# A change to a kernel

A Trainium2 kernel in raw Bass for eight cores. Each change is traced through the code before it is run; then its result is given, and at the end why.

## The inputs

From the reference program:

~~~python
D_MODEL = 1024
BATCH = 8
SEQ = 2048
DEPTH = 1
CHUNK = 64
Q_BLOCK = 128
N_MEM = 256
N_DIFF_HEADS = 4
DIFF_V_DIM = D_MODEL // 2 // N_DIFF_HEADS
DIFF_QK_DIM = DIFF_V_DIM // 2
N_FOX_HEADS = 4
FOX_HEAD_DIM = D_MODEL // 2 // N_FOX_HEADS
N_CROSS_HEADS = 4
CROSS_HEAD_DIM = D_MODEL // N_CROSS_HEADS
N_BUCKETS = 32
MAX_DISTANCE = 128
N_GROUPS = 4
EXPERTS_PER_GROUP = 4
N_EXPERTS = N_GROUPS * EXPERTS_PER_GROUP
TOP_K_IN_GROUP = 2
D_EXPERT = D_MODEL // 2
FORGET_BIAS_INIT = 2.0
EPS = 1e-6
NEG_INF = -1e30
DIFF_WIDTH = N_DIFF_HEADS * DIFF_V_DIM
FOX_WIDTH = N_FOX_HEADS * FOX_HEAD_DIM
MIX_WIDTH = DIFF_WIDTH + FOX_WIDTH
COL_SIZES = [
    N_DIFF_HEADS * 2 * DIFF_QK_DIM,
    N_DIFF_HEADS * 2 * DIFF_QK_DIM,
    DIFF_WIDTH,
    FOX_WIDTH,
    FOX_WIDTH,
    FOX_WIDTH,
    N_FOX_HEADS,
]
IN_COLS = sum(COL_SIZES)
SPLITS = [int(v) for v in np.cumsum(COL_SIZES)[:-1]]
def setup_inputs(seed: int = 0) -> dict:
    key = jax.random.key(seed)
    ks = iter(jax.random.split(key, 48))
    L, D = DEPTH, D_MODEL
    def nrm(shape, scale):
        return scale * jax.random.normal(next(ks), shape, jnp.float32)
    def gain(shape):
        return 1.0 + nrm(shape, 0.02)
    return {
        "x": nrm((BATCH, SEQ, D), 1.0),
        "mem": nrm((BATCH, N_MEM, D), 1.0),
        "rel_bias": nrm((N_BUCKETS, N_DIFF_HEADS), 0.5),
        "norm_mix_g": gain((L, D)),
        "w_in": nrm((L, D, IN_COLS), D ** -0.5),
        "b_forget": FORGET_BIAS_INIT + nrm((L, N_FOX_HEADS), 0.1),
        "diff_q_norm_g": gain((L, DIFF_QK_DIM)),
        "diff_k_norm_g": gain((L, DIFF_QK_DIM)),
        "diff_lambda_q1": nrm((L, DIFF_QK_DIM), 0.1),
        "diff_lambda_k1": nrm((L, DIFF_QK_DIM), 0.1),
        "diff_lambda_q2": nrm((L, DIFF_QK_DIM), 0.1),
        "diff_lambda_k2": nrm((L, DIFF_QK_DIM), 0.1),
        "diff_subln_g": gain((L, DIFF_V_DIM)),
        "fox_q_norm_g": gain((L, FOX_HEAD_DIM)),
        "fox_k_norm_g": gain((L, FOX_HEAD_DIM)),
        "fox_out_norm_g": gain((L, FOX_HEAD_DIM)),
        "w_out": nrm((L, MIX_WIDTH, D), MIX_WIDTH ** -0.5),
        "norm_cross_g": gain((L, D)),
        "norm_mem_g": gain((L, D)),
        "w_cq": nrm((L, D, D), D ** -0.5),
        "w_ckv": nrm((L, D, 2 * D), D ** -0.5),
        "cross_q_norm_g": gain((L, CROSS_HEAD_DIM)),
        "cross_k_norm_g": gain((L, CROSS_HEAD_DIM)),
        "w_co": nrm((L, D, D), D ** -0.5),
        "norm_ffn_g": gain((L, D)),
        "w_group_router": nrm((L, D, N_GROUPS), D ** -0.5),
        "b_group_router": nrm((L, N_GROUPS), 0.01),
        "w_expert_router": nrm((L, D, N_EXPERTS), D ** -0.5),
        "b_expert_router": nrm((L, N_EXPERTS), 0.01),
        "w_exp_gate": nrm((L, N_EXPERTS, D, D_EXPERT), D ** -0.5),
        "w_exp_up": nrm((L, N_EXPERTS, D, D_EXPERT), D ** -0.5),
        "w_exp_down": nrm((L, N_EXPERTS, D_EXPERT, D), D_EXPERT ** -0.5),
    }
~~~

## The kernel

This version passes the check below. Parts that the changes do not touch are left out, as marked.

~~~python
import math
from contextlib import ExitStack
import numpy as np
import concourse.bass as bass
import concourse.mybir as mybir
from concourse.bass_utils import run_bass_kernel_spmd
F32 = mybir.dt.float32
BF16 = mybir.dt.bfloat16
AF = mybir.ActivationFunctionType
ALU = mybir.AluOpType
AX = mybir.AxisListType
S = 2048
D = 1024
NT = 16
# ... lines 15 to 24 left out
    def at(self, *event, by=1):
        self.count += by
        self.table[event] = self.count
        return self.sem
    def no(self, *event):
        if self.counted is None:
            return 0
        return self.counted[self.name][event]
    def all(self):
        if self.counted is None:
            return 0
        return max(self.counted[self.name].values())
# ... lines 37 to 40 left out
    def wait_ge(self, signal, value):
        if value > self.passed.get(signal.name, 0):
            self.passed[signal.name] = value
            self.e.wait_ge(signal.sem, value)
def _t5_bucket_np(rel):
# ... lines 46 to 49 left out
    nf = np.maximum(n, 1).astype(np.float32)
    large = max_exact + (np.log(nf / np.float32(max_exact)) / np.float32(math.log(128 / max_exact))
                         * np.float32(nb - max_exact)).astype(np.int32)
    large = np.minimum(large, nb - 1)
    return ret + np.where(n < max_exact, n, large)
B_ID, B_BLK, B_ONE, B_STRI, B_IOTA, B_MF, B_MD = (128 * i for i in range(7))
F_TRI, F_ONE = 0, 128
P_PP, P_LAM, P_BF, P_RT, P_C15, P_GAIN, P_RB = 0, 10, 266, 270, 290, 294, 550
# ... lines 58 to 65 stand in the diff
    ones = np.ones((128, 128), dtype=np.float32)
    half = np.concatenate([(p == f), ((p // 64) == (f // 64)), ones, (p < f), f * ones, np.where(p <= f, 0.0, NEG),
                           np.where((p >= 64) & (f < 64), NEG, 0.0)], axis=1).astype(np.float32)
    full = np.concatenate([(p <= f), ones], axis=1).astype(np.float32)
    line = np.zeros((32, 384), dtype=np.float32)
    line[_t5_bucket_np((127 - np.arange(384)).astype(np.int32)), np.arange(384)] = 1.0
    return half, full, line
def _make_route_consts():
# ... lines 74 to 82 stand in the diff
    c[:, R_P + 1:R_P + 2] = p + 1
    return c
def moe_tiles():
    return [(slot * PER + pos, slot) for pos in range(PER) for slot in range(NSLOT) if slot * PER + pos < NTILE - 1]
# ... lines 87 to 94 left out
def start_walk():
# ... lines 96 to 108 left out
    def values(k):
        return [("mV", k, 0), ("mV", k, 1)]
    chunks = sum([head(f) for f in range(12)], []) + memory(0) + head(12) + head(13) + memory(1) + head(14) + values(0) + head(15) + values(1)
    after = {2: [("gate", 1)], 4: [("biasT",)], 8: [("split",)], 12: [("turnk", 0)], 14: [("turnk", 1)], 16: [("turnq", 0)], 18: [("turnq", 1)]}
    last = None
    for n, st in enumerate(chunks):
# ... lines 115 to 117 left out
        last = st if st[0] != "mV" else None
# ... lines 119 to 143 left out
def query_walk():
    walk = []
    for n in range(NT + 6):
        if n < NT:
            walk.append(("res", n, 0))
        late = n >= NT
# ... lines 150 to 174 left out
def build_program(counted=None):
    nc = bass.Bass("TRN2", target_bir_lowering=False)
    def din(name, shape):
        return nc.dram_tensor(name, list(shape), F32, kind="ExternalInput").ap()
# ... lines 179 to 191 left out
    full_d = din("full", [128, 256])
    line_d = din("line", [32, 384])
    par_d = din("par", [128, P_W])
    rcst_d = din("rcst", [128, R_W])
# ... lines 196 to 212 stand in the diff
    hss = sb("hss", [128, 16])
    fl = sb("fl", [128, 16, 4])
    cumL = sb("cumL", [128, 16, 4])
    wrt = sb("wrt", [128, 8, 20], BF16)
    wfb = sb("wfb", [128, 32], BF16)
# ... lines 218 to 224 stand in the diff
    bta = sb("bt", [128, 2048], BF16)
    eta = sb("et", [128, 4096], BF16)
    aux = sb("aux", [128, 8192], BF16)
    kTc = sb("kTc", [128, 4, 2, 256], BF16)
    vc = sb("vc", [128, 2, 4, 256], BF16)
# ... lines 230 to 235 stand in the diff
    pp = par[:, P_PP:P_PP + 10]
    lamw = par[:, P_LAM:P_LAM + 256].rearrange("p (k n) -> p k n", n=64)
    gfree = [par[:, P_GAIN + 128 * i:P_GAIN + 128 * (i + 1)] for i in range(2)]
# ... lines 239 to 258 left out
    rbB = rsa[0:32, 0:512].rearrange("p (h n) -> p h n", n=128)
# ... lines 260 to 263 left out
    xres = big[:, 0:32768].bitcast(F32).rearrange("p (t n) -> p t n", n=D)
# ... lines 265 to 269 left out
    line_ps = [ps[2][:, 0:384], ps[3][:, 0:384], ps[5][:, 0:384], ps[4][:, 128:512]]
# ... lines 271 to 282 left out
    yb = [h2flat[:, 12288:14336].bitcast(F32), h2flat[:, 14336:16384].bitcast(F32), kflat.bitcast(F32)]
    NY = len(yb)
    xrow = [aux[:, 1024 * i:1024 * (i + 1)] for i in range(4)]
    hrow = ET + [vflat[:, 0:1024], vflat[:, 1024:2048]]
# ... lines 287 to 292 stand in the diff
    M12 = kflat.bitcast(F32)[:, 0:512].rearrange("p (k t e) -> p k t e", k=2, t=16)
    prod = kflat.bitcast(F32)[:, 512:1024]
    maskb = vflat[:, 0:272]
    cmpb = vflat.bitcast(F32)[:, 256:1024]
    RT = rsb[0]
    RU = rsb[1]
    B1 = mflat[:, 12288:16384].rearrange("p (i b) -> p i b", b=128)
    V1 = h2flat[:, 12288:12288 + 3072].rearrange("p (i a) -> p i a", a=2 * NTILE)
    A1 = bta[:, 0:1536].rearrange("p (i a) -> p i a", a=NTILE)
    signals = []
    def signal(name):
        s = Signal(nc, name, counted)
        signals.append(s)
        return s
    got_half = signal("got_half")
    got_full = signal("got_full")
    got_par = signal("got_par")
    got_rcst = signal("got_rcst")
# ... lines 311 to 361 left out
    route_v = signal("route_v")
    route_a = signal("route_a")
# ... lines 364 to 377 left out
    tail_added = signal("tail_added")
# ... lines 379 to 387 left out
    row_stored = [signal(f"row_stored{i}") for i in range(4)]
    got_gu = [signal(f"got_gu{i}") for i in range(4)]
# ... lines 390 to 395 stand in the diff
    p_use = numbered(start, ("V", "A", "mA", "mV"))
    p_back = {k: st for st, k in p_use.items()}
    q_use = numbered(start, ("A", "mA"))
# ... lines 399 to 416 left out
    def norm_src(stage, t):
        return xst[norm_no[stage, t] % 4] if stage < 2 else xres[:, t, :]
    def heads(p):
        return PAIRS[p] if p < FOX else PAIRS[p][:1]
    out_third = [2, 0]
    tiles = moe_tiles()
# ... lines 423 to 431 stand in the diff
    ed, same = RU[:, 176:176 + NTILE], RU[:, 224:224 + NTILE]
    empty, where = RU[:, 272:272 + NTILE], RU[:, 320:320 + NTILE]
    tileb, rowb = RU[:, 416:432].bitcast(BF16), RU[:, 432:448].bitcast(BF16)
    def sp_program(sp):
        e = sp.e
        def load_rows(stage, t):
# ... lines 438 to 441 left out
            e.dma_start(out=xst[n % 4], in_=src[t * 128:(t + 1) * 128, :]).then_inc(got_x[n % 4].at(stage, t, by=16), 16)
# ... lines 443 to 450 left out
        e.dma_start(out=bt_d.rearrange("(p r) -> p r", r=1536), in_=btl.rearrange("p h v -> p (h v)")).then_inc(line_stored.at(by=16), 16)
# ... lines 452 to 454 left out
        for h in range(4):
            e.dma_start(out=BTf[:, h, :],
                        in_=bt_d[127:127 + 128 * 1535].rearrange("(p r) -> p r", r=1535)[:, 384 * h:384 * h + 256]).then_inc(got_bias.at(h, by=16), 16)
# ... lines 458 to 464 stand in the diff
        for p in range(6):
            sp.wait_ge(score_mm, score_mm.no(p, len(STEPS) - 1))
            if p == 5:
                load_gain(3)
            for H in heads(p):
                for t in (H, H + 8):
                    e.dma_start(out=xres[:, t, :], in_=x_d[t * 128:(t + 1) * 128, :]).then_inc(got_xres[t].at(by=16), 16)
        for t in range(NT):
            sp.wait_ge(row_scaled, row_scaled.no(3, t))
            e.dma_start(out=h_d[t * 128:(t + 1) * 128, :], in_=xrow[t % 4]).then_inc(row_stored[t % 4].at(t, by=16), 16)
# ... lines 475 to 481 stand in the diff
        def load_f(f):
            if f >= 12:
                po.wait_ge(proj_mm, proj_mm.no("A", f - 12, 3))
            e.dma_start(out=wslot[f % 12], in_=wqk_d[f]).then_inc(got_f[f % 12].at(f, by=16), 16)
        def load_third(k, src, what):
            e.dma_start(out=wring[k], in_=src).then_inc(got_third[k].at(*what, by=16), 16)
        def convert(n):
            ex, k = divmod(n, 3)
            dst = wgu_d[ex * 128:(ex + 1) * 128, k * 4096:(k + 1) * 4096] if k < 2 else wdn_d[ex * 128:(ex + 1) * 128, :]
            e.dma_start(out=dst, in_=w_exp_d[ex][:, k * 4096:(k + 1) * 4096]).then_inc(converted.at(n, by=16), 16)
        e.dma_start(out=half[:], in_=half_d[:, :]).then_inc(got_half.at(by=16), 16)
# ... lines 493 to 534 left out
        for st in walk:
            if st[0] == "AV":
                pace = st
            elif st[0] == "convert":
                po.wait_ge(value_mm, value_mm.no(pace[1], pace[2]))
                convert(st[1])
                if pace[1] == FOX and got_cq[2].count == 0:
                    for h in range(2, 4):
                        e.dma_start(out=wcq[h], in_=w_cq_d[h]).then_inc(got_cq[h].at(by=16), 16)
        for st in qwalk:
            if st[0] == "res":
                pace = st
            elif st[0] == "convert":
                po.wait_ge(res_mm, res_mm.no(0, pace[1], pace[2]))
                convert(st[1])
        po.wait_ge(res_mm, res_mm.no(0, NT - 1, 1))
        for hf in range(2):
# ... lines 552 to 558 stand in the diff
                                 bounds_check=last_weight, oob_is_err=False).then_inc(got_gu[slot].at(i, by=16), 16)
        def load_dn(i):
            a, slot = tiles[i]
            e.indirect_dma_start(out=wdn[slot], out_offset=None, in_=wdn_d, in_offset=bass.IndirectOffsetOnAxis(ap=idxw[:, a:a + 1], axis=0),
                                 bounds_check=last_weight, oob_is_err=False).then_inc(got_dn[slot].at(i, by=16), 16)
        def gather(i):
            a, _ = tiles[i]
            if i >= NH:
                po.wait_ge(rows_turned, rows_turned.no(i - NH))
            e.indirect_dma_start(out=hrow[i % NH], out_offset=None, in_=h_d, in_offset=bass.IndirectOffsetOnAxis(ap=idxt[:, a:a + 1], axis=0),
                                 bounds_check=last_token, oob_is_err=False).then_inc(got_rows[i % NH].at(i, by=16), 16)
        po.wait_ge(row_turned, row_turned.all())
        po.wait_ge(row_ss, row_ss.all())
        for k in range(4):
            e.memset(hrow[k], 0.0).then_inc(rows_zeroed.at(k), 1)
        po.wait_ge(converted, converted.all())
        po.wait_ge(res_mm, res_mm.all())
        for k in range(4):
            po.wait_ge(row_stored[k], row_stored[k].all())
        po.wait_ge(route_mm, route_mm.all())
        po.wait_ge(route_v, route_v.no("idxw"))
# ... lines 580 to 586 stand in the diff
        load_dn(1)
        load_gu(2)
        for k in (4, 5):
            e.memset(hrow[k], 0.0).then_inc(rows_zeroed.at(k), 1)
        load_dn(2)
        po.wait_ge(rows_zeroed, rows_zeroed.all())
# ... lines 593 to 596 left out
        for i, (a, slot) in enumerate(tiles):
            if i >= 1 and i - 1 + NH < n_sent:
                gather(i - 1 + NH)
            if i + NSLOT < n_sent:
                po.wait_ge(gu_mm, gu_mm.no(i, 1))
                load_gu(i + NSLOT)
# ... lines 603 to 608 stand in the diff
        for t in range(NT):
# ... lines 610 to 618 stand in the diff
            n = norm_no[stage, t]
            b = n % 2
            pe.wait_ge(row_scaled, row_scaled.no(stage, t))
# ... lines 622 to 641 left out
        for st in start:
            if st[0] == "row":
                turn(st[1], st[2])
            elif st[0] == "bias":
# ... lines 646 to 652 stand in the diff
                pe.wait_ge(got_wf, got_wf.all())
                pe.wait_ge(col_stored, col_stored.no(0, t))
                for c in range(8):
# ... lines 656 to 738 left out
        for st in walk:
            if st[0] == "S":
# ... lines 741 to 748 left out
                dst = psS[k % 2]
                keys, cols = slice(j * 128, (j + 1) * 128), slice(i0 * 128, i0 * 128 + ncol)
                if p >= FOX:
                    near = max(0, min(nb, 2 - (i0 - j)))
                    for c in range(2):
                        rows = slice(64 * c, 64 * c + 64)
# ... lines 755 to 882 left out
        pe.wait_ge(route_v, route_v.no("mask"))
        e.matmul(ps[1][:, 0:272], lhsT=stri, rhs=maskb, start=True, stop=False)
        for t in range(NT):
# ... lines 886 to 892 stand in the diff
                pe.wait_ge(route_v, route_v.no("B", 1))
            i = e.matmul(ps[2][:, 0:2 * NTILE], lhsT=B1[:, k, :], rhs=V1[:, k, :], start=(k == 0), stop=(k == 31))
# ... lines 895 to 904 left out
        for i in range(n_sent + 1):
            if i < n_sent:
                a, slot = tiles[i]
# ... lines 908 to 927 left out
            if i >= 1:
                slot = tiles[i - 1][1]
# ... lines 930 to 942 left out
    def act_program(ac):
        e = ac.e
        def rows(stage, t):
# ... lines 946 to 955 left out
            e.activation(out=root, in_=total, func=AF.Ln, scale=1.0 / D, bias=EPS).then_inc(row_rstd.at("ln", stage, t), 1)
            ac.wait_ge(row_rstd, row_rstd.no("ln", stage, t))
            e.activation(out=root, in_=root, func=AF.Exp, scale=-0.5).then_inc(row_rstd.at(stage, t), 1)
# ... lines 959 to 967 stand in the diff
            if st[0] == "row":
                if ahead:
                    rows(*ahead.pop(0))
# ... lines 971 to 973 left out
            elif st[0] == "V":
                _, t, hf = st
                ac.wait_ge(proj_mm, proj_mm.no(*st))
                e.activation(out=vaug[:, t, 4 * hf:4 * hf + 4, 0:128], in_=ps[p_use[st] % 4].rearrange("p (h n) -> p h n", n=128),
                             func=AF.Copy).then_inc(v_out.at(t, hf), 1)
# ... lines 979 to 1047 left out
        for st in cwalk:
# ... lines 1049 to 1055 left out
            elif st[0] == "AV":
# ... lines 1057 to 1062 left out
                ac.wait_ge(cv_recip, cv_recip.no("ln", tg, h))
                e.activation(out=rsb[u % 2], in_=rsb[u % 2], func=AF.Exp, scale=-1.0).then_inc(cv_recip.at(tg, h), 1)
        for t in range(NT):
# ... lines 1066 to 1075 stand in the diff
                ac.wait_ge(gu_mm, gu_mm.no(i - 2, 1))
            e.activation(out=xTb[i % 2], in_=psb[6].rearrange("p (c n) -> p c n", n=128), func=AF.Copy).then_inc(xT_done.at(i), 1)
        ac.wait_ge(route_v, route_v.all())
# ... lines 1079 to 1095 left out
    def dve_program(dv):
# ... lines 1097 to 1115 left out
            e.tensor_copy(out=rbB, in_=par[0:32, P_RB:P_RB + 4].unsqueeze(2).broadcast_to([32, 4, 128])).then_inc(made_lam.at("rbB"), 1)
# ... lines 1117 to 1120 left out
                e.tensor_tensor(out=lamw[:, 2 * k, :], in0=lamw[:, 2 * k, :], in1=lamw[:, 2 * k + 1, :], op=ALU.mult).then_inc(made_lam.at("prod", k), 1)
# ... lines 1122 to 1133 left out
                    e.tensor_tensor(out=cumL[:], in0=cumL[:], in1=k4[:, :, :, r], op=ALU.subtract).then_inc(aug_set.at("rest", r), 1)
# ... lines 1135 to 1156 left out
                e.tensor_tensor(out=BTf[:, :, 0:128], in0=BTf[:, :, 0:128], in1=maskd.unsqueeze(1).broadcast_to([128, 4, 128]), op=ALU.add).then_inc(bias_done.at("mask"), 1)
# ... lines 1158 to 1195 left out
        for st in walk:
            if st[0] == "O":
                _, p, I = st
                g = (p, I)
                def after(what):
                    dv.wait_ge(head_v, head_v.no(g, what))
# ... lines 1202 to 1273 left out
        dv.wait_ge(got_rcst, got_rcst.all())
        dv.wait_ge(route_mm, route_mm.all())
        e.tensor_tensor(out=rl[:], in0=ps[3][:].rearrange("p (t n) -> p t n", n=32)[:, :, 0:20], in1=par[:, P_RT:P_RT + 20].unsqueeze(1).broadcast_to([128, NT, 20]),
# ... lines 1277 to 1327 stand in the diff
        rank = ps[1][:, 0:256].rearrange("p (t e) -> p t e", e=16)
        e.tensor_tensor(out=pk, in0=M12[:], in1=rank.unsqueeze(1).broadcast_to([128, 2, 16, 16]), op=ALU.mult).then_inc(route_v.at("rm"), 1)
        after("rm")
        e.tensor_reduce(out=rnk, in_=pk2, axis=AX.X, op=ALU.add).then_inc(route_v.at("r"), 1)
        c16 = cmpb[:, 0:256].rearrange("p (e m) -> p e m", m=16)
        e.tensor_tensor(out=c16, in0=ps[1][:, 256:272].unsqueeze(2).broadcast_to([128, 16, 16]),
                        in1=rcst[:, R_THR:R_THR + 16].unsqueeze(1).broadcast_to([128, 16, 16]), op=ALU.is_gt).then_inc(route_v.at("ovc"), 1)
        after("ovc")
        e.tensor_reduce(out=ov, in_=c16, axis=AX.X, op=ALU.add).then_inc(route_v.at("ov"), 1)
        after("ov")
        e.tensor_tensor(out=c16, in0=rcst[:, R_LT:R_LT + 256].rearrange("p (e f) -> p e f", f=16),
                        in1=ov.unsqueeze(1).broadcast_to([128, 16, 16]), op=ALU.mult).then_inc(route_v.at("cumc"), 1)
        after("cumc")
        e.tensor_reduce(out=cum, in_=c16, axis=AX.X, op=ALU.add).then_inc(route_v.at("cum"), 1)
        after("cum")
        e.tensor_tensor(out=cumi, in0=cum, in1=ov, op=ALU.add).then_inc(route_v.at("cumi"), 1)
        after("cumi")
        ct = cmpb[:, 0:NTILE * 15].rearrange("p (a e) -> p a e", e=15)
        e.tensor_tensor(out=ct, in0=rcst[:, R_IOTA:R_IOTA + NTILE].unsqueeze(2).broadcast_to([128, NTILE, 15]),
                        in1=cumi[:, 0:15].unsqueeze(1).broadcast_to([128, NTILE, 15]), op=ALU.is_ge).then_inc(route_v.at("edc"), 1)
        e.memset(same, 0.0).then_inc(route_v.at("same0"), 1)
# ... lines 1349 to 1358 stand in the diff
        after("r")
        cq = cmpb[:, 0:480].rearrange("p (i m) -> p i m", m=15)
        e.tensor_tensor(out=cq, in0=rnk.unsqueeze(2).broadcast_to([128, 32, 15]),
                        in1=rcst[:, R_THR + 1:R_THR + 16].unsqueeze(1).broadcast_to([128, 32, 15]), op=ALU.is_ge).then_inc(route_v.at("qc"), 1)
        after("qc")
        e.tensor_reduce(out=quo, in_=cq, axis=AX.X, op=ALU.add).then_inc(route_v.at("q"), 1)
        e.tensor_tensor(out=pk2, in0=M12[:].rearrange("p k t e -> p (k t) e"), in1=cum.unsqueeze(1).broadcast_to([128, 32, 16]),
                        op=ALU.mult).then_inc(route_v.at("tilec"), 1)
        after("tilec")
        e.scalar_tensor_tensor(out=rowb, in0=quo, scalar=-128.0, in1=rnk, op0=ALU.mult, op1=ALU.add).then_inc(route_v.at("row"), 1)
        e.tensor_reduce(out=tilef, in_=pk2, axis=AX.X, op=ALU.add).then_inc(route_v.at("tilef"), 1)
        after("tilef")
        e.tensor_tensor(out=tileb, in0=tilef, in1=quo, op=ALU.add).then_inc(route_v.at("tile"), 1)
        after("tile")
        e.tensor_tensor(out=A1, in0=tileb.unsqueeze(2).broadcast_to([128, 32, NTILE]),
                        in1=iotab[:, 0:NTILE].unsqueeze(1).broadcast_to([128, 32, NTILE]), op=ALU.is_equal).then_inc(route_v.at("A"), 1)
# ... lines 1375 to 1387 stand in the diff
        e.tensor_scalar(out=empty, in0=tp, scalar1=0.5, scalar2=8192.0, op0=ALU.is_lt, op1=ALU.mult).then_inc(route_v.at("empty"), 1)
        after("where0")
# ... lines 1390 to 1395 stand in the diff
                if i >= 3:
                    dv.wait_ge(down_mm, down_mm.no(i - 3, 1))
                e.tensor_copy(out=aTb[(i - 1) % 2], in_=psb[7][:, 0:512].rearrange("p (f n) -> p f n", n=128)).then_inc(aT_done.at(i - 1), 1)
            if i < n_sent:
# ... lines 1400 to 1403 left out
                e.tensor_tensor(out=ab[i % 2], in0=sil[i % 2], in1=ps[2 + i % 2][:], op=ALU.mult).then_inc(a_done.at(i), 1)
            if i >= 1:
                dv.wait_ge(down_mm, down_mm.no(i - 1, 1))
# ... lines 1407 to 1419 stand in the diff
    act_program(Stream(nc.scalar))
    dve_program(Stream(nc.vector))
# ... lines 1422 to 1424 left out
def _rows(w, n):
    return w.reshape(8, 128, n).transpose(1, 0, 2).reshape(128, 8 * n)
def kernel(**inputs):
# ... lines 1428 to 1432 left out
    half, full, line = _make_consts()
# ... lines 1434 to 1436 left out
    par = np.zeros((128, P_W), dtype=np.float32)
    par[:, 0] = np.tile(p["diff_q_norm_g"], 2)
    par[:, 1] = np.tile(p["diff_k_norm_g"], 2)
# ... lines 1440 to 1474 left out
~~~

## The check

Each version is built for the chip and then run in the instruction-level simulator with its race detector on. The run must end, and the outputs must be finite and agree with the reference within bounds. A version can fail by a data race, a semaphore race, a deadlock, NaN or inf, wrong values, a read of memory that it has not written, or a refusal by the build. The simulator fills memory that was never written with NaN and refuses most reads of bytes that still belong to an earlier tile.

## Change 1, to the kernel above

~~~diff
--- before.py
+++ after.py
@@ -58,8 +58,9 @@
 P_W = 554
 NSLOT, PER = 4, 12
 NTILE = NSLOT * PER
-R_IOTA, R_STRI, R_TOK, R_PRI, R_THR, R_LT, R_P = 0, 128, 256, 288, 292, 308, 564
-R_W = 566
+R_IOTA, R_TOK, R_THR, R_LT, R_P, R_TIE, R_SLOT = 0, 128, 160, 176, 432, 434, 450
+R_W = 454
+EARLY = 28
 def _make_consts():
     p = np.arange(128)[:, None]
     f = np.arange(128)[None, :]
@@ -74,9 +75,10 @@
     c = np.zeros((128, R_W), dtype=np.float32)
     p = np.arange(128)[:, None]
     c[:, R_IOTA:R_IOTA + 128] = np.arange(128)
-    c[:, R_STRI:R_STRI + 128] = p < np.arange(128)
     c[:, R_TOK:R_TOK + 32] = np.arange(32) % 16
-    c[:, R_PRI:R_PRI + 4] = 4 - np.arange(4)
+    e, f = np.arange(4)[:, None], np.arange(4)[None, :]
+    c[:, R_TIE:R_TIE + 16] = np.where(f < e, 0.0, np.where(f > e, 2e-38, 1.0)).reshape(1, 16)
+    c[:, R_SLOT:R_SLOT + 3] = PER * np.arange(1, 4)
     c[:, R_THR:R_THR + 16] = 128 * np.arange(16)
     c[:, R_LT:R_LT + 256] = (np.arange(16)[None, :] < np.arange(16)[:, None]).reshape(1, 256)
     c[:, R_P:R_P + 1] = p
@@ -196,17 +198,15 @@
     out_d = nc.dram_tensor("out", [S, D], F32, kind="ExternalOutput").ap()
     wgu_d = nc.dram_tensor("wgu", [16 * 128, 8192], BF16, kind="Internal").ap()
     wdn_d = nc.dram_tensor("wdn", [16 * 128, 4096], BF16, kind="Internal").ap()
-    y_d = nc.dram_tensor("yrows", [(NTILE - 1) * 128, D], F32, kind="Internal").ap()
+    ye_d = nc.dram_tensor("yearly", [EARLY * 128, D], F32, kind="Internal").ap()
+    yl_d = nc.dram_tensor("ylate", [(NTILE - 1 - EARLY) * 128, D], F32, kind="Internal").ap()
     bt_d = nc.dram_tensor("btline", [128 * 1536], F32, kind="Internal").ap()
     h_d = nc.dram_tensor("hrows", [S, D], BF16, kind="Internal").ap()
     es = ExitStack()
     def sb(name, shape, dt=F32):
         return es.enter_context(nc.sbuf_tensor(name, list(shape), dt))
     half = sb("half_sb", [128, 896], BF16)
-    full = sb("full_sb", [128, 256])
-    line = sb("line_sb", [32, 384])
-    par = sb("par_sb", [128, P_W])
-    rcst = sb("rcst_sb", [128, R_W])
+    misc = sb("misc", [128, 2048])
     lams = sb("lams", [128, 8])
     sm = sb("sm", [128, 8])
     rcp = sb("rcp", [128, 8])
@@ -218,7 +218,10 @@
     rl = sb("rl", [128, 16, 20])
     idxw = sb("idxw", [128, NTILE], mybir.dt.int32)
     idxt = sb("idxt", [128, NTILE], mybir.dt.int32)
-    idxy = sb("idxy", [128, 32], mybir.dt.int32)
+    idxe = sb("idxe", [128, 32], mybir.dt.int32)
+    idxl = sb("idxl", [128, 32], mybir.dt.int32)
+    gke = sb("gke", [128, 32])
+    gkl = sb("gkl", [128, 32])
     gk = sb("gk", [128, 32])
     sqa = sb("sq", [128, 1024], BF16)
     rsa = sb("rs", [128, 1024])
@@ -230,6 +233,8 @@
     wrall = sb("wrall", [128, 12288], BF16)
     mixT = sb("mixT", [128, 8, S], BF16)
     big = sb("big", [128, 49408], BF16)
+    par, full, rcst = misc[:, 0:P_W], misc[:, P_W:P_W + 256], misc[:, P_W + 256:P_W + 256 + R_W]
+    line = misc[0:32, 1280:1664]
     ident, blk, ones = half[:, B_ID:B_ID + 128], half[:, B_BLK:B_BLK + 128], half[:, B_ONE:B_ONE + 128]
     stri, iotab = half[:, B_STRI:B_STRI + 128], half[:, B_IOTA:B_IOTA + 128]
     maskf, maskd = half[:, B_MF:B_MF + 128], half[:, B_MD:B_MD + 128]
@@ -287,6 +292,7 @@
     NH = len(hrow)
     xTb = [rsb[i].bitcast(BF16).rearrange("p (c n) -> p c n", n=128) for i in range(2)]
     tail = [mflat[:, 2048 * i:2048 * (i + 1)].bitcast(F32) for i in range(8)]
+    early = [misc[:, 1024 * i:1024 * (i + 1)] for i in range(2)]
     ab = [bta[:, 512 * i:512 * (i + 1)] for i in range(2)]
     aTb = [bta[:, 1024 + 512 * i:1024 + 512 * (i + 1)].rearrange("p (f n) -> p f n", n=128) for i in range(2)]
     sil = sqb
@@ -390,6 +396,10 @@
     got_dn = [signal(f"got_dn{i}") for i in range(4)]
     got_rows = [signal(f"got_rows{i}") for i in range(6)]
     sent = [signal(f"sent{i}") for i in range(3)]
+    got_early = [signal(f"got_early{i}") for i in range(2)]
+    early_added = signal("early_added")
+    early_clear = signal("early_clear")
+    values_done = signal("values_done")
     got_tail = [signal(f"got_tail{i}") for i in range(4)]
     start = start_walk()
     walk = attention_walk()
@@ -423,9 +433,8 @@
     n_sent = len(tiles)
     def bc4(ap2):
         return ap2.unsqueeze(2).broadcast_to([128, NT, 4])
-    pri = rcst[:, R_PRI:R_PRI + 4].unsqueeze(1).broadcast_to([128, NT, 4])
-    mg, eg, sel, m1 = (RT[:, 64 * i:64 * (i + 1)].rearrange("p (t g) -> p t g", g=4) for i in range(4))
-    m2 = RT[:, 256:320].rearrange("p (t g) -> p t g", g=4)
+    mg, eg, sel, ranke = (RT[:, 64 * i:64 * (i + 1)].rearrange("p (t g) -> p t g", g=4) for i in range(4))
+    rankg = RT[:, 256:320].rearrange("p (t g) -> p t g", g=4)
     gmax, sumg, pg, v1, v2, dd, e2, tmp1 = (RT[:, 320 + 16 * i:336 + 16 * i] for i in range(8))
     rnk, quo, tilef, slot_row = (RU[:, 32 * i:32 * (i + 1)] for i in range(4))
     ov, cum, cumi = RU[:, 128:144], RU[:, 144:160], RU[:, 160:176]
@@ -458,7 +467,7 @@
         load_gain(1)
         load_rows(1, 0)
         load_rows(1, 1)
-        e.dma_start(out=rcst[:], in_=rcst_d[:, :]).then_inc(got_rcst.at(by=16), 16)
+        e.dma_start(out=rcst, in_=rcst_d[:, :]).then_inc(got_rcst.at(by=16), 16)
         sp.wait_ge(aug_turned, aug_turned.all())
         sp.wait_ge(proj_mm, proj_mm.all())
         load_gain(2)
@@ -475,7 +484,8 @@
         for i, (a, slot) in enumerate(tiles):
             sp.wait_ge(y_lower, y_lower.no(i))
             sp.wait_ge(y_upper, y_upper.no(i))
-            e.dma_start(out=y_d[a * 128:(a + 1) * 128, :], in_=yb[i % NY]).then_inc(sent[i % NY].at(i, by=16), 16)
+            dst = ye_d[i * 128:(i + 1) * 128, :] if i < EARLY else yl_d[(i - EARLY) * 128:(i - EARLY + 1) * 128, :]
+            e.dma_start(out=dst, in_=yb[i % NY]).then_inc(sent[i % NY].at(i, by=16), 16)
         sp.wait_ge(out_stored, out_stored.all())
     def pool_program(po):
         e = po.e
@@ -552,7 +562,8 @@
             load_third(out_third[hf], w_co_d[hf], ("co", hf))
         last_weight = e.to_reg(16 * 128 - 1)
         last_token = e.to_reg(S - 1)
-        last_y = e.to_reg((NTILE - 1) * 128 - 1)
+        last_early = e.to_reg(EARLY * 128 - 1)
+        last_late = e.to_reg((NTILE - 1 - EARLY) * 128 - 1)
         def load_gu(i):
             a, slot = tiles[i]
             e.indirect_dma_start(out=wgu[slot], out_offset=None, in_=wgu_d, in_offset=bass.IndirectOffsetOnAxis(ap=idxw[:, a:a + 1], axis=0),
@@ -580,7 +591,10 @@
         load_gu(0)
         load_dn(0)
         load_gu(1)
-        po.wait_ge(route_v, route_v.all())
+        po.wait_ge(route_v, route_v.no("A"))
+        e.tensor_tensor(out=V1[:, :, NTILE:2 * NTILE], in0=A1, in1=rcst[:, R_TOK:R_TOK + 32].unsqueeze(2).broadcast_to([128, 32, NTILE]),
+                        op=ALU.mult).then_inc(values_done.at(), 1)
+        po.wait_ge(route_v, route_v.no("idxt"))
         po.wait_ge(rows_zeroed, rows_zeroed.no(3))
         for i in range(4):
             gather(i)
@@ -603,6 +617,21 @@
             if i >= 1 and i - 1 + NSLOT < n_sent:
                 po.wait_ge(down_mm, down_mm.no(i - 1, 1))
                 load_dn(i - 1 + NSLOT)
+            t = i - EARLY - 2
+            if 0 <= t < NT:
+                for k in range(NY):
+                    last = max(n for n in range(EARLY) if n % NY == k)
+                    po.wait_ge(sent[k], sent[k].no(last))
+                po.wait_ge(route_v, route_v.all())
+                if t == 0:
+                    e.memset(misc[:], 0.0).then_inc(early_clear.at(), 1)
+                    po.wait_ge(early_clear, early_clear.all())
+                for k in range(2):
+                    if t >= 1:
+                        po.wait_ge(early_added, early_added.no(t - 1, k))
+                    e.indirect_dma_start(out=early[k], out_offset=None, in_=ye_d,
+                                         in_offset=bass.IndirectOffsetOnAxis(ap=idxe[:, 16 * k + t:16 * k + t + 1], axis=0),
+                                         bounds_check=last_early, oob_is_err=False).then_inc(got_early[k].at(t, by=16), 16)
         po.wait_ge(down_mm, down_mm.all())
         for k in range(NY):
             po.wait_ge(sent[k], sent[k].all())
@@ -610,9 +639,9 @@
             if t >= 4:
                 po.wait_ge(tail_added, tail_added.no(t - 4, 1))
             for k in range(2):
-                e.indirect_dma_start(out=tail[2 * (t % 4) + k], out_offset=None, in_=y_d,
-                                     in_offset=bass.IndirectOffsetOnAxis(ap=idxy[:, 16 * k + t:16 * k + t + 1], axis=0),
-                                     bounds_check=last_y, oob_is_err=False).then_inc(got_tail[t % 4].at(t, k, by=16), 16)
+                e.indirect_dma_start(out=tail[2 * (t % 4) + k], out_offset=None, in_=yl_d,
+                                     in_offset=bass.IndirectOffsetOnAxis(ap=idxl[:, 16 * k + t:16 * k + t + 1], axis=0),
+                                     bounds_check=last_late, oob_is_err=False).then_inc(got_tail[t % 4].at(t, k, by=16), 16)
     def pe_program(pe):
         e = pe.e
         def turn(stage, t):
@@ -646,7 +675,7 @@
                 pe.wait_ge(got_full, got_full.all())
                 pe.wait_ge(made_lam, made_lam.no("rbB"))
                 for h in range(4):
-                    i = e.matmul(line_ps[h], lhsT=rbB[:, h, :], rhs=line[:, :], start=True, stop=True)
+                    i = e.matmul(line_ps[h], lhsT=rbB[:, h, :], rhs=line, start=True, stop=True)
                 i.then_inc(bias_mm.at(), 1)
             elif st[0] == "logit":
                 t = st[1]
@@ -886,7 +915,8 @@
             i = e.matmul(ps[1][:, 16 * (t + 1):272].rearrange("p (t e) -> p t e", e=16), lhsT=ones,
                          rhs=maskb[:, 16 * t:16 * (t + 1)].unsqueeze(1).broadcast_to([128, NT - t, 16]), start=False, stop=(t == NT - 1))
         i.then_inc(rank_mm.at(), 1)
-        pe.wait_ge(route_v, route_v.no("values"))
+        pe.wait_ge(values_done, values_done.all())
+        pe.wait_ge(route_v, route_v.no("B", 0))
         pe.wait_ge(route_a, route_a.no("VP"))
         for k in range(32):
             if k == 16:
@@ -959,9 +989,9 @@
         flf = fl[:].rearrange("p t h -> p (t h)")
         first = [(st[1], st[2]) for st in start if st[0] == "row"]
         rows(*first[0])
-        e.dma_start(out=par[:], in_=par_d[:, :]).then_inc(got_par.at(by=16), 16)
-        e.dma_start(out=line[:], in_=line_d[:, :]).then_inc(got_full.at(0, by=16), 16)
-        e.dma_start(out=full[:], in_=full_d[:, :]).then_inc(got_full.at(1, by=16), 16)
+        e.dma_start(out=par, in_=par_d[:, :]).then_inc(got_par.at(by=16), 16)
+        e.dma_start(out=line, in_=line_d[:, :]).then_inc(got_full.at(0, by=16), 16)
+        e.dma_start(out=full, in_=full_d[:, :]).then_inc(got_full.at(1, by=16), 16)
         rows(*first[1])
         ahead = first[2:]
         for st in start:
@@ -1066,10 +1096,10 @@
             rows(3, t)
         ac.wait_ge(route_v, route_v.no("eg"))
         e.activation(out=eg, in_=eg, func=AF.Exp).then_inc(route_a.at("eg"), 1)
+        ac.wait_ge(route_v, route_v.no("A"))
+        e.activation(out=V1[:, :, 0:NTILE], in_=A1, func=AF.Copy, scale=rcst[:, R_P + 1:R_P + 2]).then_inc(route_a.at("VP"), 1)
         ac.wait_ge(route_v, route_v.no("dd"))
         e.activation(out=e2, in_=dd, func=AF.Exp).then_inc(route_a.at("e2"), 1)
-        ac.wait_ge(route_v, route_v.no("A"))
-        e.activation(out=V1[:, :, 0:NTILE], in_=A1, func=AF.Copy, scale=rcst[:, R_P + 1:R_P + 2]).then_inc(route_a.at("VP"), 1)
         def store_xT(i):
             ac.wait_ge(rows_turned, rows_turned.no(i))
             if i >= 2:
@@ -1277,51 +1307,43 @@
                         op=ALU.add).then_inc(route_v.at("logits"), 1)
         def after(what):
             dv.wait_ge(route_v, route_v.no(what))
-        def first_of_max(mask, values, top, what):
-            e.tensor_reduce(out=top, in_=values, axis=AX.X, op=ALU.max).then_inc(route_v.at(what, "max"), 1)
-            dv.wait_ge(route_v, route_v.no(what, "max"))
-            e.tensor_tensor(out=mask, in0=values, in1=bc4(top), op=ALU.is_equal).then_inc(route_v.at(what, "eq"), 1)
-            dv.wait_ge(route_v, route_v.no(what, "eq"))
-            e.tensor_tensor(out=mask, in0=mask, in1=pri, op=ALU.mult).then_inc(route_v.at(what, "pri"), 1)
-            dv.wait_ge(route_v, route_v.no(what, "pri"))
-            e.tensor_reduce(out=tmp1, in_=mask, axis=AX.X, op=ALU.max).then_inc(route_v.at(what, "best"), 1)
-            dv.wait_ge(route_v, route_v.no(what, "best"))
-            e.tensor_tensor(out=mask, in0=mask, in1=bc4(tmp1), op=ALU.is_equal).then_inc(route_v.at(what), 1)
+        def ranks(rank, values, what):
+            d = prod[:, 0:256].rearrange("p (t e f) -> p t e f", e=4, f=4)
+            e.tensor_tensor(out=d, in0=values.unsqueeze(2).broadcast_to([128, NT, 4, 4]), in1=values.unsqueeze(3).broadcast_to([128, NT, 4, 4]),
+                            op=ALU.subtract).then_inc(route_v.at(what, "less"), 1)
+            dv.wait_ge(route_v, route_v.no(what, "less"))
+            d3 = prod[:, 0:256].rearrange("p (t n) -> p t n", n=16)
+            e.tensor_tensor(out=d3, in0=d3, in1=rcst[:, R_TIE:R_TIE + 16].unsqueeze(1).broadcast_to([128, NT, 16]), op=ALU.is_ge).then_inc(route_v.at(what, "ge"), 1)
+            dv.wait_ge(route_v, route_v.no(what, "ge"))
+            e.tensor_reduce(out=rank, in_=d, axis=AX.X, op=ALU.add).then_inc(route_v.at(what), 1)
         after("logits")
-        first_of_max(mg, rl[:, :, 0:4], gmax, "mg")
-        e.tensor_tensor(out=eg, in0=rl[:, :, 0:4], in1=bc4(gmax), op=ALU.subtract).then_inc(route_v.at("eg"), 1)
+        ranks(rankg, rl[:, :, 0:4], "rankg")
+        after("rankg")
+        p4 = prod[:, 0:256].rearrange("p (t e g) -> p t e g", e=4, g=4)
+        e.tensor_scalar(out=mg, in0=rankg, scalar1=0.0, scalar2=None, op0=ALU.is_equal).then_inc(route_v.at("mg"), 1)
         after("mg")
-        p4 = prod[:, 0:256].rearrange("p (t e g) -> p t e g", e=4, g=4)
-        e.tensor_tensor(out=p4, in0=rl[:, :, 4:20].rearrange("p t (g e) -> p t e g", e=4),
-                        in1=mg.unsqueeze(2).broadcast_to([128, NT, 4, 4]), op=ALU.mult).then_inc(route_v.at("pick"), 1)
+        e.tensor_tensor(out=p4, in0=mg.unsqueeze(2).broadcast_to([128, NT, 4, 4]),
+                        in1=rl[:, :, 4:20].rearrange("p t (g e) -> p t e g", e=4), op=ALU.mult).then_inc(route_v.at("pick"), 1)
         after("pick")
         e.tensor_reduce(out=sel, in_=p4, axis=AX.X, op=ALU.add).then_inc(route_v.at("sel"), 1)
+        e.memset(maskb[:, 256:272], 0.0).then_inc(route_v.at("mask0"), 1)
         after("sel")
-        first_of_max(m1, sel, v1, "m1")
-        after("m1")
-        e.scalar_tensor_tensor(out=sel, in0=m1, scalar=-1e30, in1=sel, op0=ALU.mult, op1=ALU.add).then_inc(route_v.at("rest"), 1)
-        after("rest")
-        first_of_max(m2, sel, v2, "m2")
-        e.tensor_tensor(out=dd, in0=v2, in1=v1, op=ALU.subtract).then_inc(route_v.at("dd"), 1)
-        after("m2")
-        for k, mk in ((0, m1), (1, m2)):
-            e.tensor_tensor(out=M12[:, k].rearrange("p t (g e) -> p t g e", e=4), in0=mg.unsqueeze(3).broadcast_to([128, NT, 4, 4]),
-                            in1=mk.unsqueeze(2).broadcast_to([128, NT, 4, 4]), op=ALU.mult).then_inc(route_v.at("M", k), 1)
-        e.memset(maskb[:, 256:272], 0.0).then_inc(route_v.at("mask0"), 1)
-        dv.wait_ge(route_v, route_v.no("M", 1))
-        e.tensor_tensor(out=maskb[:, 0:256].rearrange("p (t e) -> p t e", e=16), in0=M12[:, 0], in1=M12[:, 1], op=ALU.add).then_inc(route_v.at("mask"), 1)
-        dv.wait_ge(route_a, route_a.no("eg"))
-        e.tensor_reduce(out=sumg, in_=eg, axis=AX.X, op=ALU.add).then_inc(route_v.at("sumg"), 1)
-        after("sumg")
-        e.reciprocal(out=pg, in_=sumg).then_inc(route_v.at("pg"), 1)
-        dv.wait_ge(route_a, route_a.no("e2"))
-        e.tensor_scalar(out=dd, in0=e2, scalar1=1.0, scalar2=None, op0=ALU.add).then_inc(route_v.at("den"), 1)
-        after("den")
-        e.reciprocal(out=dd, in_=dd).then_inc(route_v.at("iden"), 1)
-        after("iden")
-        e.tensor_tensor(out=gk[:, 0:16], in0=dd, in1=pg, op=ALU.mult).then_inc(route_v.at("g1"), 1)
-        after("g1")
-        e.tensor_tensor(out=gk[:, 16:32], in0=gk[:, 0:16], in1=e2, op=ALU.mult).then_inc(route_v.at("g2"), 1)
+        ranks(ranke, sel, "ranke")
+        after("ranke")
+        def chosen(out, scalar, op, what):
+            c = prod[:, 256:320].rearrange("p (t e) -> p t e", e=4)
+            e.tensor_scalar(out=c, in0=ranke, scalar1=scalar, scalar2=None, op0=op).then_inc(route_v.at(what, "rank"), 1)
+            dv.wait_ge(route_v, route_v.no(what, "rank"))
+            e.tensor_tensor(out=out.rearrange("p t (g e) -> p t g e", e=4), in0=c.unsqueeze(2).broadcast_to([128, NT, 4, 4]),
+                            in1=mg.unsqueeze(3).broadcast_to([128, NT, 4, 4]), op=ALU.mult).then_inc(route_v.at(what), 1)
+        chosen(maskb[:, 0:256].rearrange("p (t e) -> p t e", e=16), 2.0, ALU.is_lt, "mask")
+        after("mask")
+        chosen(M12[:, 0], 0.0, ALU.is_equal, "M1")
+        after("M1")
+        chosen(M12[:, 1], 1.0, ALU.is_equal, "M2")
+        e.tensor_reduce(out=gmax, in_=rl[:, :, 0:4], axis=AX.X, op=ALU.max).then_inc(route_v.at("gmax"), 1)
+        after("gmax")
+        e.tensor_tensor(out=eg, in0=rl[:, :, 0:4], in1=bc4(gmax), op=ALU.subtract).then_inc(route_v.at("eg"), 1)
         pk = prod.rearrange("p (k t e) -> p k t e", k=2, t=16)
         pk2 = prod.rearrange("p (i e) -> p i e", e=16)
         dv.wait_ge(rank_mm, rank_mm.all())
@@ -1349,10 +1371,10 @@
         after("edc")
         e.tensor_reduce(out=ed, in_=ct, axis=AX.X, op=ALU.add).then_inc(route_v.at("ed"), 1)
         after("ed")
-        for slot in range(NSLOT):
-            e.tensor_tensor(out=same[:, slot * PER + 1:(slot + 1) * PER], in0=ed[:, slot * PER + 1:(slot + 1) * PER],
-                            in1=ed[:, slot * PER:(slot + 1) * PER - 1], op=ALU.is_equal).then_inc(route_v.at("same", slot), 1)
-        dv.wait_ge(route_v, route_v.no("same", NSLOT - 1))
+        by_slot = [x.rearrange("p (s n) -> p s n", n=PER) for x in (same, ed)]
+        e.tensor_tensor(out=by_slot[0][:, :, 1:PER], in0=by_slot[1][:, :, 1:PER], in1=by_slot[1][:, :, 0:PER - 1],
+                        op=ALU.is_equal).then_inc(route_v.at("same"), 1)
+        after("same")
         e.scalar_tensor_tensor(out=ed, in0=same, scalar=32.0, in1=ed, op0=ALU.mult, op1=ALU.add).then_inc(route_v.at("edskip"), 1)
         after("edskip")
         e.tensor_scalar(out=idxw[:], in0=ed, scalar1=128.0, scalar2=rcst[:, R_P:R_P + 1], op0=ALU.mult, op1=ALU.add).then_inc(route_v.at("idxw"), 1)
@@ -1375,13 +1397,14 @@
         e.tensor_tensor(out=B1[:, 0:16, :], in0=rowb[:, 0:16].unsqueeze(2).broadcast_to([128, 16, 128]),
                         in1=iotab.unsqueeze(1).broadcast_to([128, 16, 128]), op=ALU.is_equal).then_inc(route_v.at("B", 0), 1)
         after("A")
-        e.tensor_tensor(out=V1[:, :, NTILE:2 * NTILE], in0=A1, in1=rcst[:, R_TOK:R_TOK + 32].unsqueeze(2).broadcast_to([128, 32, NTILE]),
-                        op=ALU.mult).then_inc(route_v.at("values"), 1)
         e.tensor_tensor(out=B1[:, 16:32, :], in0=rowb[:, 16:32].unsqueeze(2).broadcast_to([128, 16, 128]),
                         in1=iotab.unsqueeze(1).broadcast_to([128, 16, 128]), op=ALU.is_equal).then_inc(route_v.at("B", 1), 1)
-        e.tensor_scalar(out=tilef, in0=tileb, scalar1=128.0, scalar2=None, op0=ALU.mult).then_inc(route_v.at("start"), 1)
-        after("start")
-        e.tensor_tensor(out=idxy[:], in0=tilef, in1=rowb, op=ALU.add).then_inc(route_v.at("idxy"), 1)
+        e.tensor_reduce(out=v1, in_=sel, axis=AX.X, op=ALU.max).then_inc(route_v.at("v1"), 1)
+        e.scalar_tensor_tensor(out=rankg, in0=ranke, scalar=1.0, in1=sel, op0=ALU.is_equal, op1=ALU.mult).then_inc(route_v.at("v2c"), 1)
+        after("v2c")
+        e.tensor_reduce(out=v2, in_=rankg, axis=AX.X, op=ALU.add).then_inc(route_v.at("v2"), 1)
+        after("v2")
+        e.tensor_tensor(out=dd, in0=v2, in1=v1, op=ALU.subtract).then_inc(route_v.at("dd"), 1)
         dv.wait_ge(table_mm, table_mm.all())
         tp, tk = ps[2][:, 0:NTILE], ps[2][:, NTILE:2 * NTILE]
         e.tensor_scalar(out=where, in0=tk, scalar1=128.0, scalar2=-1.0, op0=ALU.mult, op1=ALU.add).then_inc(route_v.at("where0"), 1)
@@ -1390,6 +1413,41 @@
         e.tensor_tensor(out=where, in0=where, in1=tp, op=ALU.add).then_inc(route_v.at("where"), 1)
         after("where")
         e.tensor_tensor(out=idxt[:], in0=where, in1=empty, op=ALU.add).then_inc(route_v.at("idxt"), 1)
+        dv.wait_ge(route_a, route_a.no("eg"))
+        e.tensor_reduce(out=sumg, in_=eg, axis=AX.X, op=ALU.add).then_inc(route_v.at("sumg"), 1)
+        at3 = prod[:, 0:96].rearrange("p (i m) -> p i m", m=3)
+        e.tensor_tensor(out=at3, in0=tileb.unsqueeze(2).broadcast_to([128, 32, 3]), in1=rcst[:, R_SLOT:R_SLOT + 3].unsqueeze(1).broadcast_to([128, 32, 3]),
+                        op=ALU.is_ge).then_inc(route_v.at("slotc"), 1)
+        after("slotc")
+        e.tensor_reduce(out=slot_row, in_=at3, axis=AX.X, op=ALU.add).then_inc(route_v.at("slot"), 1)
+        e.tensor_scalar(out=tilef, in0=tileb, scalar1=float(NSLOT), scalar2=None, op0=ALU.mult).then_inc(route_v.at("tile4"), 1)
+        after("tile4")
+        e.scalar_tensor_tensor(out=tilef, in0=slot_row, scalar=1.0 - NSLOT * PER, in1=tilef, op0=ALU.mult, op1=ALU.add).then_inc(route_v.at("order"), 1)
+        after("order")
+        e.scalar_tensor_tensor(out=tilef, in0=tilef, scalar=128.0, in1=rowb, op0=ALU.mult, op1=ALU.add).then_inc(route_v.at("idxy"), 1)
+        after("idxy")
+        e.tensor_scalar(out=quo, in0=tilef, scalar1=128.0 * EARLY, scalar2=None, op0=ALU.is_lt).then_inc(route_v.at("early"), 1)
+        e.tensor_scalar(out=rnk, in0=tilef, scalar1=128.0 * EARLY, scalar2=8192.0, op0=ALU.is_ge, op1=ALU.mult).then_inc(route_v.at("late"), 1)
+        after("late")
+        e.tensor_tensor(out=idxe[:], in0=rnk, in1=tilef, op=ALU.add).then_inc(route_v.at("idxe"), 1)
+        e.tensor_scalar(out=tilef, in0=tilef, scalar1=-128.0 * EARLY, scalar2=None, op0=ALU.add).then_inc(route_v.at("shift"), 1)
+        after("shift")
+        e.scalar_tensor_tensor(out=idxl[:], in0=quo, scalar=8192.0, in1=tilef, op0=ALU.mult, op1=ALU.add).then_inc(route_v.at("idxl"), 1)
+        e.reciprocal(out=pg, in_=sumg).then_inc(route_v.at("pg"), 1)
+        dv.wait_ge(route_a, route_a.no("e2"))
+        e.tensor_scalar(out=dd, in0=e2, scalar1=1.0, scalar2=None, op0=ALU.add).then_inc(route_v.at("den"), 1)
+        after("den")
+        e.reciprocal(out=dd, in_=dd).then_inc(route_v.at("iden"), 1)
+        after("iden")
+        e.tensor_tensor(out=gk[:, 0:16], in0=dd, in1=pg, op=ALU.mult).then_inc(route_v.at("g1"), 1)
+        after("g1")
+        e.tensor_tensor(out=gk[:, 16:32], in0=gk[:, 0:16], in1=e2, op=ALU.mult).then_inc(route_v.at("g2"), 1)
+        after("g2")
+        e.tensor_tensor(out=gke[:], in0=gk[:], in1=quo, op=ALU.mult).then_inc(route_v.at("gke"), 1)
+        after("gke")
+        e.tensor_tensor(out=gkl[:], in0=gk[:], in1=gke[:], op=ALU.subtract).then_inc(route_v.at("gkl"), 1)
+        def add_rows(t, k, rows, gate):
+            return e.scalar_tensor_tensor(out=xres[:, t, :], in0=rows, scalar=gate[:, 16 * k + t:16 * k + t + 1], in1=xres[:, t, :], op0=ALU.mult, op1=ALU.add)
         for i in range(n_sent + 1):
             if i >= 1:
                 dv.wait_ge(a_turned, a_turned.no(i - 1))
@@ -1407,13 +1465,19 @@
                 if i - 1 >= NY:
                     dv.wait_ge(sent[(i - 1) % NY], sent[(i - 1) % NY].no(i - 1 - NY))
                 e.tensor_copy(out=yb[(i - 1) % NY][:, 512:1024], in_=ps[5][:]).then_inc(y_upper.at(i - 1), 1)
+            t = i - EARLY - 3
+            if 0 <= t < NT:
+                for k in range(2):
+                    dv.wait_ge(got_early[k], got_early[k].no(t))
+                    if k == 1:
+                        dv.wait_ge(early_added, early_added.no(t, 0))
+                    add_rows(t, k, early[k], gke).then_inc(early_added.at(t, k), 1)
         for t in range(NT):
             dv.wait_ge(got_tail[t % 4], got_tail[t % 4].no(t, 1))
             for k in range(2):
                 if k == 1:
                     dv.wait_ge(tail_added, tail_added.no(t, 0))
-                e.scalar_tensor_tensor(out=xres[:, t, :], in0=tail[2 * (t % 4) + k], scalar=gk[:, 16 * k + t:16 * k + t + 1], in1=xres[:, t, :],
-                                       op0=ALU.mult, op1=ALU.add).then_inc(tail_added.at(t, k), 1)
+                add_rows(t, k, tail[2 * (t % 4) + k], gkl).then_inc(tail_added.at(t, k), 1)
     sp_program(Stream(nc.sync))
     pool_program(Stream(nc.gpsimd))
     pe_program(Stream(nc.tensor))
~~~

### Trace

1. The diff in order:
 - Constants: `R_STRI` and `R_PRI` go, `R_TIE` and `R_SLOT` come, `R_W` = 454, `EARLY` = 28.
 - DRAM: `y_d` splits into `ye_d` (3584 rows) and `yl_d` (2432 rows).
 - SBUF: `par`, `full`, `rcst`, `line` become views of `misc` [128, 2048]; `idxy` becomes `idxe` and `idxl`; `gke` and `gkl` are new; `early` is two 1024-column views of `misc`.
 - Signals: `got_early` (2), `early_added`, `early_clear`, `values_done`.
 - SP: the destination of each store is chosen by `i`.
 - Pool: multiplies the upper half of `V1`, waits for "idxt" instead of all of `route_v`, gathers early rows in the tile loop, and gathers the tail from `yl_d`.
 - PE: waits for `values_done` and "B", 0.
 - ACT: "VP" moves before "e2".
 - DVE: ranks replace `first_of_max`, gates are computed later, early and late indices are new, early adds run in the tile loop.

2. Do the views overlap? `par` is 0..554, `full` 554..810, `rcst` 810..1264, `line` 1280..1664. They are disjoint. Inside `rcst`: IOTA 0..128, TOK 128..160, THR 160..176, LT 176..432, P 432..434, TIE 434..450, SLOT 450..453. Disjoint.

3. Does SBUF still fit? The line numbers account for every `sb` line. Bytes per partition: half 1792, misc 8192, lams/sm/rcp 96, hss/fl/cumL/wrt/wfb 960, rl 1280, idxw/idxt 384, the five 32-column tensors 640, sq 2048, rs 4096, bt 4096, et 8192, aux 16384, kTc 4096, vc 4096, wrall 24576, mixT 32768, big 98816. The sum is 212512. The Trainium skill gives about 208 KiB usable after the descriptor scratch, 212992 bytes. It fits by a few hundred bytes, a thin margin that builder-owned constants could press.

4. Are the ranks right? `d[e,f]` = v_f − v_e, compared `is_ge` with 0 for f<e, 2e-38 for f>e, 1.0 on the diagonal. The diagonal gives 0, an earlier tie counts, a later tie does not. Rank 0 is the first maximum, as before. `chosen` with `is_lt` 2 marks both winners; `c` is rewritten only after "mask" and after "M1". "rm" overwrites `prod`, and `after("gmax")` has already passed a count above "M2". `maskb` columns 256..272 are zeroed before "mask" on the same counter, which PE waits on.

5. Pool's multiply: `V1[:, :, 48:96]` from `A1` and `rcst`, all SBUF, so GpSimd may do it. It waits for "A". `h2flat` was last read for `route_mm`, which Pool has waited on in full. ACT writes columns 0:48, other bytes. PE waits for both halves and for "B", 0, which the old "values" wait had covered implicitly. DVE later writes `ab` over `A1`; it has by then waited on `table_mm`, which follows both readers. Closed.

6. Can the reordering deadlock? `route_a` is now eg 1, VP 2, e2 3. VP waits for "A"; DVE issues "A", then "B" 1, then "dd" before waiting on `table_mm`. PE needs VP and `values_done`, neither of which waits for anything after `table_mm`. e2 waits for "dd", already issued. ACT then waits for all of `route_v`, and DVE needs only e2 by then. No cycle.

7. The hidden role of Pool's old `route_v.all()`: it preceded memsets of `hrow[4]`, `hrow[5]` over `vflat`, which holds `cmpb`. Is `cmpb` still read? Its last reader is "q", before "tilec" and "A"; Pool waits for "idxt", later still. Closed.

8. Indices. tile = 12·slot+pos; `slot_row` counts 12, 24, 36, so 4·tile − 47·slot = 4·pos + slot, which is `i` in `moe_tiles`, since only the last pair is dropped. Tile 14 (slot 1, pos 2) gives 56−47 = 9 = 4·2+1. Row numbers below 3584 are early. `idxe` adds 8192 to late rows, past 3583. `idxl` subtracts 3584, and an early row gets at least 4608, past 2431. Both skip with `oob_is_err=False`, and none is negative. `quo` and `rnk` are reused after their last reads.

9. Skipped rows leave old bytes under a zero gate. For `early`, the memset clears both buffers first and later leftovers are gathered rows. For `tail`, nothing clears `mflat`: is it NaN as fp32? When the tail gathers start it holds gathered expert weights, bf16. An fp32 takes its exponent from the upper bf16, which is finite, so the product with `gkl` = gk − gk·1 = 0 is 0. Closed on the visible data.

10. Is the `misc` memset safe? At i = 30 Pool waits for `route_v.all()`. DVE's final `rcst` read is "slotc", and ACT's is VP, before e2, which precedes the last counts. `par`, `full` and `line` serve stages whose results feed the routing logits. `early_clear` orders the memset before the gather.

11. Early loop by hand. At i = 30, t = 0, Pool waits for the stores of tiles 27, 25, 26, the last early ones of the three semaphores. Can tile 28's store on `sent[1]` fill in for 25? The store of 28 follows y_upper(28), which waited for `sent[1].no(25)`. No. At i = 31 DVE waits for `got_early` t = 0 and adds; Pool at i = 31 waits for `early_added` of t = 0. At i = 45 Pool does t = 15, and DVE adds it at i = 46, inside its 48 trips. Pool at i = 30 needs gu_mm(30) and down_mm(29), which need DVE only through trip 30. No cycle; one gather per `got_early[k]` is in flight.

12. `xres` is read again by tail adds. The add for t = 15 precedes y_upper(46) on DVE's FIFO queue; SP's last store waits for that, Pool waits for `sent` in full, and DVE waits for `got_tail`. `gkl` reaches DVE by the same chain through `route_v.all()`.

13. No fault was found. The riskiest access is the tail add over skipped rows of uncleared `mflat`, closed by the `gkl` subtraction and finite bf16 contents; next is the thin SBUF margin. The forecast is a pass.

Verdict before the run: it passes the check (chance of passing: 82 in 100).

### Result

The version passed the check. It also gave the right result on a Trainium2 chip.

## Why change 1 passed

A near version produced NaN or inf:

~~~text
NonfiniteError: misc has 34592 nan elements, 26.3916015625%
~~~

From that version to this one:

~~~diff
--- before.py
+++ after.py
@@ -399,4 +399,5 @@
     got_early = [signal(f"got_early{i}") for i in range(2)]
     early_added = signal("early_added")
+    early_clear = signal("early_clear")
     values_done = signal("values_done")
     got_tail = [signal(f"got_tail{i}") for i in range(4)]
@@ -623,4 +624,7 @@
                     po.wait_ge(sent[k], sent[k].no(last))
                 po.wait_ge(route_v, route_v.all())
+                if t == 0:
+                    e.memset(misc[:], 0.0).then_inc(early_clear.at(), 1)
+                    po.wait_ge(early_clear, early_clear.all())
                 for k in range(2):
                     if t >= 1:
~~~

The most fragile point is the first early add. `early[1]` is columns 1024 to 2048 of `misc`. Only `rcst` (up to 1264, all partitions) and `line` (1280 to 1664, partitions 0 to 31) ever wrote there. Late tokens get an index past `last_early`, so with `oob_is_err=False` the gather skips their rows. `add_rows` still reads them, and a zero in `gke` does not cancel NaN. `e.memset(misc[:], 0.0)` gives every skipped row a finite value first.

The near version lacked the memset and its `early_clear` wait. Its message fits: 34592 is 26.39% of 131072, one 128 × 1024 view. An unwritten row holds 784 NaN on partitions 32 to 127 and 400 on partitions 0 to 31. 38 × 784 + 12 × 400 = 34592, so 50 skipped rows account for it exactly. The read is likely the t = 0, k = 1 add; the message names only `misc`. The NaN fill is the checker's rule; the skipping follows from the code and this count.

The memset itself is safe. `po.wait_ge(route_v, route_v.all())` puts it after DVE's last `rcst` read ("slotc") and, through "e2", after ACT's "VP".

The trace in hindsight. The forecast was right. Steps 9 and 10 decided it: skipped rows keep old bytes under a zero gate, the memset clears them, and the memset follows the last printed readers. One phrase in step 9 is false: "later leftovers are gathered rows". A partition skipped at every trip so far still holds the memset's zeros; both cases are finite. Step 13 ranked the uncleared `mflat` first, while the near run shows the early view breaking.

The byte sum in step 3 recounts to 212512, and the build accepting it settles the doubt about the margin. The pass also settles finiteness of `mflat` for this input. Steps 5 and 9 rested on left-out lines for `h2flat` and `mflat`.

To carry over. When an indirect gather may skip rows and a zero gate is meant to cancel them, check that every byte of the destination view was written with finite values before the first add, above all when the view is carved from a buffer with unused columns or partitions.
